# A change to a kernel

A Trainium2 kernel in raw Bass. Each change is traced through the code before it is run; then its result is given, and at the end why.

## The inputs

From the reference program:

~~~python
D_MODEL = 1024
BATCH = 1
SEQ = 256
DEPTH = 1
HEAD_DIM = 64
MIX_WIDTH = D_MODEL
A_WIDTH = D_MODEL // 4
A_HEADS = A_WIDTH // HEAD_DIM
A_DK = HEAD_DIM
A_DV = HEAD_DIM
B_WIDTH = D_MODEL // 2
B_BLOCKS = B_WIDTH // HEAD_DIM
B_CONV = 4
LRU_C = 8.0
C_WIDTH = MIX_WIDTH - A_WIDTH - B_WIDTH
C_HEADS = C_WIDTH // HEAD_DIM
C_DV = HEAD_DIM
C_DK = C_DV // 2
C_GATE_RANK = 16
C_GATE_NORM = 16.0
CHUNK = 64
D_FF = 2688
FFN_CONV = 3
EPS = 1e-6
F_FLOOR = 1e-20
IN_SIZES = (A_HEADS * A_DK, A_HEADS * A_DK, A_HEADS * A_DV, A_HEADS * A_DV,
            B_WIDTH, B_WIDTH,
            C_HEADS * C_DK, C_HEADS * C_DK, C_WIDTH, C_WIDTH, C_GATE_RANK)
IN_SPLITS = tuple(int(s) for s in np.cumsum(IN_SIZES)[:-1])
IN_COLS = int(sum(IN_SIZES))
DEPTH_2 = 2
BLK = 128
GRID_W = 64
WIN_HEADS = 4
WIN_KV_HEADS = 2
WINDOW = 128
MLA_HEADS = 4
MLA_Q_RANK = 256
MLA_KV_RANK = 128
MLA_NOPE = 64
MLA_ROPE = 32
MLA_V = 64
AX_HEADS = 4
AX_KV_HEADS = 2
DIFF_HEADS = 4
DIFF_QK = 32
def setup_inputs(seed=0):
    out = dict(first_inputs(seed))
    for name, value in second_inputs(seed + 1).items():
        if name != "x":
            out[name + "_2"] = value
    return out
def setup_inputs(seed=0):
    import zlib
    import numpy as np
    out = dict(_drawn_inputs(seed))
    spreads = {}
    factors = {'hgrn_norm': 3.765,
     'rg_b_a': 8.0,
     'rg_b_x': 4.866,
     'gla_b_gate': 4.128,
     'gla_norm': 3.719,
     'win_sink_2': 8.0,
     'mla_q_norm_2': 8.0,
     'mla_kv_norm_2': 8.0,
     'ax_q_norm_2': 8.0,
     'ax_k_norm_2': 8.0,
     'diff_subln_2': 8.0}
    for name, (base, spread) in spreads.items():
        noise = np.random.default_rng([zlib.crc32(name.encode()), seed]).standard_normal(out[name].shape)
        drawn = base * np.exp(spread * noise) if base else spread * noise
        out[name] = jnp.asarray(drawn.astype(out[name].dtype))
    for name, factor in factors.items():
        out[name] = (out[name] * factor).astype(out[name].dtype)
    return out
~~~

## The kernel

This version passes the check below. Parts that the changes do not touch are left out, as marked.

~~~python
from contextlib import ExitStack
import numpy as np
import concourse.bass as bass
from concourse import mybir
from concourse.alu_op_type import AluOpType as ALU
F32 = mybir.dt.float32
BF16 = mybir.dt.bfloat16
I32 = mybir.dt.int32
F32R = mybir.dt.float32r
ACT = mybir.ActivationFunctionType
X = mybir.AxisListType.X
P = 128
S = 256
M = S // P
D = 1024
KD = D // P
HALF = 512
# ... lines 18 to 25 left out
LEVELS = [1, 2, 4, 8, 16, 32, 64, 128]
LEV_N = len(LEVELS) + 1
# ... lines 28 to 44 left out
WCOLS = 256
# ... lines 46 to 49 left out
PWIN_V, PAX_V, PAX_Q, PAX_K, PKR, PDF_V = 0, 128, 256, 512, 640, 672
BESIDE = [(c, z) for c in range(5, len(IN2_CHUNKS)) for z in range(2)]
FFN_TILES = [FT1] + [FT2] * (2 * LAYERS)
# ... lines 53 to 58 left out
CHUNKS = ([("t", 0, j) for j in range(len(T_ORDER))] + [("tok", 0, j) for j in range(len(TOK_ORDER))]
# ... lines 60 to 64 left out
CHUNK_NO = {c: i for i, c in enumerate(CHUNKS)}
# ... lines 66 to 71 left out
UNITS = [(kind, m, pr) for kind in KINDS for m in range(M) for pr in range(4 if kind == "dif" else 2)]
# ... lines 73 to 110 left out
        self.sem, self.n, self.at, self.counted = sem, 0, {}, False
    def one(self, event=None, by=1):
        self.n += by
        self.at[event] = self.n
        return by
# ... lines 116 to 122 left out
def program(nc, A, C, out):
    ctx = ExitStack()
    with ctx:
        def sb(name, shape, dt=F32):
            return ctx.enter_context(nc.sbuf_tensor(name, shape, dt))
        bank = [ctx.enter_context(nc.psum_tensor(f"bank{i}", [P, HALF], F32)) for i in range(8)]
        signals = []
        def signal(name):
            signals.append(Signal(ctx.enter_context(nc.semaphore(name))))
            return signals[-1]
        own_v, own_a, own_p = signal("vector_own"), signal("scalar_own"), signal("pool_own")
# ... lines 134 to 141 left out
        wt_high, wt_low_v, wt_low_p = signal("weights_high"), signal("weights_low_vector"), signal("weights_low_pool")
        dn_high, dn_low = signal("down_high"), signal("down_low")
        t_done, tok_done = signal("feature_product_done"), signal("token_product_done")
# ... lines 145 to 153 left out
        h_high, h_low = signal("h_high"), signal("h_low")
        cleared_p, first_cols_turned, first_cols_ok = signal("cleared"), signal("mix_gain_transposed"), signal("mix_gain_copied")
        cols_turned, cols_ok = signal("columns_transposed"), signal("columns_copied")
        t_copied_v, t_copied_a = signal("features_copied_vector"), signal("features_copied_scalar")
        tok_copied_a = signal("tokens_copied_scalar")
# ... lines 159 to 161 left out
        dist_in, decay_ok, q_decayed, k_decayed = signal("distance_done"), signal("decay_done"), signal("q_decayed"), signal("k_decayed")
        scored, selected, o_done = signal("scores_done"), signal("scores_selected"), signal("heads_done")
# ... lines 164 to 169 stand in the diff
            "lru_remainder", "lru_root", "lru_gelu", "lru_input", "lru_state", "lru_out", "lru_high"))
        proj_v, proj_a = signal("projection_copied_vector"), signal("projection_copied_scalar")
# ... lines 172 to 176 left out
        qk_turned, qk_copied = signal("qk_transposed"), signal("qk_copied")
# ... lines 178 to 181 left out
        hi_gu = [sb(f"hi_gu{i}", [P, KD * WCOLS], F32R) for i in range(2)]
        lo_gu = [sb(f"lo_gu{i}", [P, KD * WCOLS], F32R) for i in range(2)]
# ... lines 184 to 187 left out
        xTh, xTl = xT[:, :, 0, :], xT[:, :, 1, :]
# ... lines 189 to 192 left out
        proj = sb("proj", [P, M, IN2])
# ... lines 194 to 204 left out
        zeros = sb("zeros", [P, HALF], BF16)
# ... lines 206 to 245 left out
        ig = proj[:, :, 0:D]
        gq, gk, lf = c(3, S), c(3, S), c(3, S)
        cum = c(2, 3, S)
        dd, ee = c(3 * S), c(3 * S)
        qs = c(2, 3, S)
        ks = c(2, 3, S)
# ... lines 252 to 264 left out
        gbt, ra, xc, gi = g4[:, 0:4, :], g4[:, 4:8, :], b4[:, 0:4, :], b4[:, 4:8, :]
# ... lines 266 to 268 left out
        e3 = ee.rearrange("p (a b) -> p a b", a=3)
        z2, a2, z3 = dd[:, 0:S], dd[:, S:2 * S], dd[:, 2 * S:3 * S]
        def xp(b):
            return xpv[:, b // 2, b % 2, :]
        def col(name, i=0, count=1):
            return par1[:, PAR_AT[name] + i:PAR_AT[name] + i + count]
# ... lines 275 to 294 left out
        SCALE_A, SCALE_B, SCALE_C, SCALE_D = HD ** -0.5, (NOPE + ROPE) ** -0.5, HD ** -0.5, 32 ** -0.5
# ... lines 296 to 312 left out
        def copied_views(b, l, c, m):
            dst, src = proj[:, m, TOKENS2[c]:TOKENS2[c] + width_of(CHUNK_NO["in2", l, c])], b[:, 0:width_of(CHUNK_NO["in2", l, c])]
            if c == 0:
                dst = dst.rearrange("p (b a d) -> p b a d", b=2, a=2)
                src = src.rearrange("p (a b d) -> p b a d", a=2, b=2)
            return dst, src
# ... lines 319 to 325 stand in the diff
        def third_place(c):
            return CHUNKS[c][0] != "in2" and CHUNKS[c][2] == 2
        def high_of(c):
            return (hi_out2 if third_place(c) else hi_out3) if outside_ring(c) else hi_gu[c % 2]
# ... lines 330 to 344 left out
        def split_views(tensors, c):
            kind, _, j = CHUNKS[c]
# ... lines 347 to 373 left out
        def tile_no(f, j):
            return FFN_FIRST[f] + j
        def downs_after(f, j):
            return [j + 2] if j + 2 < FFN_TILES[f] else []
        def wait_low(eng, c):
            s = wt_low_p if c in low_by_pool else wt_low_v
            eng.wait_ge(s.sem, s[c])
# ... lines 381 to 401 left out
        NORMS = [(1.0, EPS1, False, None), (1.0, EPS1, False, ("out", 0)), (1.0, EPS1, False, ("ffn", 0))]
# ... lines 403 to 405 left out
        LAST = len(NORMS) - 1
# ... lines 407 to 533 left out
        def pool_program(pool):
            def weights_low(c):
                pool.wait_ge(wt_high.sem, wt_high[c])
                for staged, high, low in split_views([st_gu[c % 2], high_of(c), low_of(c)], c):
                    i = pool.tensor_tensor(low, staged, high.bitcast(F32), ALU.subtract)
                i.then_inc(wt_low_p.sem, wt_low_p.one(c))
            for g in range(2):
                pool.memset(wab[g], 0.0).then_inc(cleared_p.sem, cleared_p.one("gates" if g == 1 else None))
            pool.memset(ones[:, :], 1.0).then_inc(cleared_p.sem, cleared_p.one("ones"))
            pool.memset(zeros[:, :], 0.0).then_inc(cleared_p.sem, cleared_p.one("zeros"))
            pool.memset(xpv, 0.0).then_inc(cleared_p.sem, cleared_p.one("xp"))
            weights_low(0)
# ... lines 546 to 565 stand in the diff
                pool.tensor_tensor(sil[:, m, :], sil[:, m, :], gain_bc, ALU.mult).then_inc(gate_gained.sem, gate_gained.one(m))
            def axial_gains(l, m):
# ... lines 568 to 572 left out
            def rotate(m, a, b_, cosv, sinv, heads, event=None):
# ... lines 574 to 583 left out
                last = pool.tensor_tensor(b_, b_, t1, ALU.add)
# ... lines 585 to 618 left out
        def tensor_program(pe):
            def mm3(o, lhs, rhs, start, stop, **kw):
                pe.matmul(o, lhs[0], rhs[0], start=start, stop=False, **kw)
                pe.matmul(o, lhs[0], rhs[1], start=False, stop=False, **kw)
                return pe.matmul(o, lhs[1], rhs[0], start=False, stop=stop, **kw)
            def turn(src, event, m):
                for q in range(2):
                    if isinstance(event, int):
                        pe.wait_ge(normed_v.sem, normed_v[event, m, q])
# ... lines 628 to 633 stand in the diff
            def first_norm():
                for j in range(KD // 2):
# ... lines 636 to 640 left out
                    for z in range(2):
                        for m in range(M):
# ... lines 643 to 655 stand in the diff
                ms_ = slice(m * P, (m + 1) * P)
                wait_low(pe, c)
                for k in range(KD):
# ... lines 659 to 661 left out
                i.then_inc(tok_done.sem, tok_done.one((c, m)))
# ... lines 663 to 665 left out
            def gate_up(f, j, event=None):
                g, c = tile_no(f, j), CHUNK_NO["ffn", f, j]
                gate, up = bank[4 + g % 2], bank[6 + g % 2]
                hv, lv = pair_view(high_of(c), c), pair_view(low_of(c), c)
                wait_low(pe, c)
                for w, b, done in ((0, gate, gate_done), (1, up, up_done)):
                    for k in range(KD):
# ... lines 673 to 675 left out
                        pe.matmul(b[:, :], hv[:, w, k, :], xT[:, k, :, :].rearrange("p a b -> p (a b)"), start=k == 0, stop=k == KD - 1,
                                  skip_group_check=True)
# ... lines 678 to 686 left out
            def gate_up_tokens(f, j, m, event=None, turned=None):
                g, c = tile_no(f, j), CHUNK_NO["ffn", f, j]
                o = bank[(4, 6)[m] + g % 2][:, 0:S].rearrange("p (w n) -> p w n", w=2)
                hv, lv = pair_view(high_of(c), c), pair_view(low_of(c), c)
# ... lines 691 to 698 left out
                done = tok_gate_up if m == 0 else up_done
                i.then_inc(done.sem, done.one(g))
            def down(f, j, m):
                g, last = tile_no(f, j), j == FFN_TILES[f] - 1
# ... lines 703 to 706 left out
                for h in range(2):
                    hs, ts = slice(h * HALF, (h + 1) * HALF), slice(m * P, (m + 1) * P)
                    i = mm3(bank[2 * m + h][:, :], (actTh[:, t, ts], actTl[:, t, ts]), (hi_dn[t][:, hs], lo_dn[t][:, hs]),
                            j == 0, last, skip_group_check=True)
                if last:
                    i.then_inc(sum_done.sem, sum_done.one((f, m)))
                elif m == 1:
                    i.then_inc(down_done.sem, down_done.one(g))
# ... lines 715 to 726 stand in the diff
                    turn_products(tile_no(f, 1))
                    down(f, 0, 1)
# ... lines 729 to 734 left out
                    for j in tail:
                        down(f, j, m)
# ... lines 737 to 748 stand in the diff
            pe.wait_ge(t_copied_v.sem, t_copied_v["q0"])
            t_block(2, 0, 4)
            pe.wait_ge(t_copied_a.sem, t_copied_a["q1"])
            t_block(2, 1, 5)
            pe.wait_ge(t_copied_v.sem, t_copied_v["f0"])
# ... lines 754 to 758 left out
            i.then_inc(t_done.sem, t_done.one((3, 0)))
            pe.wait_ge(t_copied_a.sem, t_copied_a["lr"])
# ... lines 761 to 763 left out
            def chunk(j):
                c = 4 + j
                if j < 4:
                    for z in range(2):
                        if j == 0:
                            if z == 1:
                                pe.wait_ge(z_in.sem, z_in[0])
                        else:
                            pe.wait_ge(t_copied_a.sem, t_copied_a[c - 1, z])
                        t_block(c, z, 6 + z)
# ... lines 774 to 794 stand in the diff
                for b in range(4):
                    for r, (head, _, _, _) in enumerate(BANK_HEADS[b]):
                        v0 = (head * HD) if head < 4 else 512 + (head - 4) * HD
                        i = pe.matmul(bank[6 + m][:, head * HD:(head + 1) * HD], scoreT[:, part, BANK_SLOT[b] + r, :], ig[:, vt, v0:v0 + HD],
                                      start=(part == 0), stop=(part != 1), skip_group_check=True)
# ... lines 800 to 810 stand in the diff
            chunk(0)
            pe.wait_ge(t_copied_v.sem, t_copied_v["q2"])
            pe.wait_ge(t_copied_a.sem, t_copied_a["k2"])
            pe.wait_ge(forget_in.sem, forget_in[0])
            for lev in range(LEV_N):
# ... lines 816 to 836 stand in the diff
                cn = CHUNK_NO["out", 0, j]
                hv, lv = cols_view(high_of(cn), cn), cols_view(low_of(cn), cn)
# ... lines 839 to 843 left out
                if blocks[-1] == KD - 1:
                    i.then_inc(tok_done.sem, tok_done.one((cn, m)))
# ... lines 846 to 856 left out
            for m in range(M):
                for j in range(2):
                    out_part(m, j, (0, 1, 6, 7))
                for j in range(2, 4):
                    token_half(CHUNK_NO["out", 0, j], m, bank[2 * m + 1][:, (j % 2) * WCOLS:(j % 2 + 1) * WCOLS])
            ffn(0, 1, n)
            def first_projections(l):
# ... lines 864 to 870 stand in the diff
                token_half(c, 1, bank[1][:, 0:WCOLS], i)
                token_half(c + 1, 1, bank[3][:, 0:width_of(c + 1)])
            def mixers(l):
                i = 3 + 3 * l
                def half(c, z):
                    cn = CHUNK_NO["in2", l, c]
                    if c == 2:
                        pe.wait_ge(h_low.sem, h_low[i, 1, z])
# ... lines 879 to 883 left out
                    hv, lv = cols_view(high_of(cn), cn), cols_view(low_of(cn), cn)
# ... lines 885 to 888 left out
                def axial_turn(w):
# ... lines 890 to 894 left out
                    for b in range(2 - w):
                        for m in range(M):
                            src = proj[:, m, PAX_Q + b * P:PAX_Q + (b + 1) * P] if w == 0 else proj[:, m, PAX_K:PAX_K + P]
# ... lines 898 to 925 left out
                        pe.wait_ge(rotated.sem, rotated["mla", l, 1])
                        pe.wait_ge(up_kv_copied.sem, up_kv_copied[l, 1])
                    else:
                        pe.wait_ge(qk_copied.sem, qk_copied[(l, "mla", w, 0) if p0 else (l, "mla", 0, 2)])
# ... lines 930 to 933 left out
                    t.then_inc(qk_turned.sem, qk_turned.one((l, "mla", w, p0)))
# ... lines 935 to 951 left out
                        pe.wait_ge(qk_copied.sem, qk_copied[l, "mla", 1, 2])
# ... lines 953 to 1011 left out
                        pe.wait_ge(qk_copied.sem, qk_copied[l, "mla", 1, 2])
# ... lines 1013 to 1015 left out
                def out_part(m, j, q):
                    cn = CHUNK_NO["out2", l, j]
                    hv, lv = cols_view(high_of(cn), cn), cols_view(low_of(cn), cn)
# ... lines 1019 to 1024 left out
                    if q == 1:
                        p.then_inc(tok_done.sem, tok_done.one((cn, m)))
# ... lines 1027 to 1032 left out
                half(4, 1)
                units = len(UNITS)
# ... lines 1035 to 1040 stand in the diff
                        half(*BESIDE[s])
                    if s < units:
# ... lines 1043 to 1077 left out
        def scalar_program(act):
            def weights_high(c):
                act.wait_ge(wt_loaded[c % 2].sem, wt_loaded[c % 2][c])
                used = before_in_ring(c)
                if used is not None and used >= 0:
                    wait_used(act, used)
                for staged, high in split_views([st_gu[c % 2], high_of(c)], c):
                    i = act.activation(high, staged, ACT.Copy)
                i.then_inc(wt_high.sem, wt_high.one(c))
# ... lines 1087 to 1091 left out
            def turned_high(event, m, quads=(0, 1)):
                for q in quads:
                    act.wait_ge(h_turned.sem, h_turned[event, m, q])
                    act.activation(hT_quad(xTh, m, q), turn_bank(event, m, q)[:, :].rearrange("p (a b) -> p a b", a=4), ACT.Copy).then_inc(
                        h_high.sem, h_high.one((event, m, q)))
# ... lines 1097 to 1115 left out
            def deviation(i, m):
# ... lines 1117 to 1125 left out
                act.wait_ge(var_done.sem, var_done[i, m])
                act.activation(sd[:, m:m + 1], ms[:, m:m + 1], ACT.Sqrt, scale=1.0 / D).then_inc(dev_done.sem, dev_done.one((i, m)))
# ... lines 1128 to 1139 stand in the diff
                    weights_high(CHUNK_NO["ffn", f, j])
                turned_high(i, 0)
                deviation(i, 1)
                turned_high(i, 1)
            def first_downs(f):
                if f % 2 == 0:
                    last = CHUNK_NO["out" if f == 0 else "out2", 0 if f == 0 else (f - 2) // 2, 3]
                    act.wait_ge(tok_done.sem, tok_done[last, 1])
                for j in range(2):
                    down_weights_high(tile_no(f, j))
            def ffn(f):
# ... lines 1151 to 1153 left out
                for m in range(M):
                    for g in range(tile_no(f, 0), tile_no(f, by_tokens)):
                        done = tok_gate_up if m == 0 else up_done
# ... lines 1157 to 1224 left out
            act.activation(a2, a2, ACT.Exp, scale=-1.0).then_inc(own_a.sem, own_a.one())
            act.wait_ge(own_a.sem, own_a.n)
            act.activation(a2, a2, ACT.Ln, bias=1.0).then_inc(z_log.sem, z_log.one(0))
            act.activation(lf[:, 0:2, :], lf[:, 0:2, :], ACT.Ln).then_inc(forget_log.sem, forget_log.one(0))
            act.wait_ge(cleared_p.sem, cleared_p["xp"])
            def decays(lev):
                act.wait_ge(dist_in.sem, dist_in[lev])
                act.activation(dd, dd, ACT.Abs).then_inc(own_a.sem, own_a.one())
                act.wait_ge(own_a.sem, own_a.n)
                if lev > 1:
# ... lines 1235 to 1253 stand in the diff
                    act.wait_ge(lru_gated.sem, lru_gated[g, pair])
                    for b in (2 * pair, 2 * pair + 1):
                        i = act.activation(dst[:, b, :], bank[6 + pair][:, (b % 2) * S:(b % 2 + 1) * S], ACT.Sigmoid, bias=col(bias, b))
                    i.then_inc(lru_gate_ok.sem, lru_gate_ok.one((g, pair)))
            def head_squares(m, part, sq):
                act.wait_ge(o_done.sem, o_done[m, part])
                if m == 0:
# ... lines 1261 to 1290 stand in the diff
                    i.then_inc(own_a.sem, own_a.one())
# ... lines 1292 to 1299 stand in the diff
            act.activation(xTh[:, 2:6, :], gi, ACT.Copy).then_inc(lru_high.sem, lru_high.one(0))
            head_squares(1, 2, dd)
            act.wait_ge(head_var.sem, head_var[0])
            act.activation(hrs, hsum, ACT.Sqrt).then_inc(head_dev.sem, head_dev.one(0))
            act.wait_ge(gate_gained.sem, gate_gained[1])
            weights_high(CHUNK_NO["out", 0, 2])
            for j, dst in enumerate((0, 1, 6, 7)):
                act.wait_ge(heads_turned.sem, heads_turned[j])
                act.activation(xTh[:, dst, :], bank[4 + j][:, 0:S], ACT.Copy).then_inc(heads_high.sem, heads_high.one(j))
# ... lines 1309 to 1314 left out
            def mixers(l):
                def project(c, z):
                    cn, b = CHUNK_NO["in2", l, c], (bank[(0, 2)[c] + z] if c < 2 else bank[6 + z])
                    done = t_done if c in FEATURES2 else tok_done
                    act.wait_ge(done.sem, done[cn, z])
                    if c not in FEATURES2:
                        dst, src = copied_views(b, l, c, z)
# ... lines 1322 to 1401 left out
        def vector_program(dve):
            def weights_low(c):
                if c in low_by_pool:
                    return
                dve.wait_ge(wt_high.sem, wt_high[c])
                for staged, high, low in split_views([st_gu[c % 2], high_of(c), low_of(c)], c):
                    i = dve.tensor_tensor(low, staged, high.bitcast(F32), ALU.subtract)
                i.then_inc(wt_low_v.sem, wt_low_v.one(c))
# ... lines 1410 to 1413 left out
            def own():
                dve.wait_ge(own_v.sem, own_v.n)
# ... lines 1416 to 1420 left out
            def add(i, m, h):
                xs = x[:, m, h * HALF:(h + 1) * HALF]
                wait_summed(dve, i, m, h)
                dve.scalar_tensor_tensor(out=xs, in0=xs, scalar=NORMS[i][0], in1=bank[2 * m + h][:, :], op0=ALU.mult, op1=ALU.add,
                                         accum_out=row_sum[:, m, h:h + 1]).then_inc(x_added.sem, x_added.one((i, m, h)))
# ... lines 1426 to 1476 left out
            def norm_behind_out(i, f):
                for h in range(2):
                    add(i, 0, h)
# ... lines 1480 to 1490 stand in the diff
                    turned_low(i, 0)
                turned_low(i, 1)
                if not f:
                    weights_low(CHUNK_NO["ffn", f, 1])
# ... lines 1495 to 1578 left out
            dve.reciprocal(lbt, lb).then_inc(own_v.sem, own_v.one())
            own()
            dve.tensor_tensor(lbt, lb, lbt, ALU.mult).then_inc(own_v.sem, own_v.one())
            own()
            dve.tensor_tensor(lb, lbt, lbt, ALU.subtract).then_inc(own_v.sem, own_v.one())
# ... lines 1584 to 1590 stand in the diff
            weights_low(3)
            dve.wait_ge(t_done.sem, t_done[2, 0])
            dve.tensor_scalar(gq[:, 2, :], bank[4][:, 0:S], 32 ** -0.5, None, ALU.mult).then_inc(t_copied_v.sem, t_copied_v.one("q2"))
# ... lines 1594 to 1596 left out
            for b in range(2):
                dve.tensor_scalar(gk[:, b, :], gk[:, b, :], oml[:, b:b + 1], None, ALU.mult)
                dve.tensor_scalar(lf[:, b, :], ee[:, b * S:(b + 1) * S], oml[:, b:b + 1], lb[:, b:b + 1], ALU.mult, ALU.add).then_inc(
                    own_v.sem, own_v.one())
# ... lines 1601 to 1618 left out
            def decays(lev):
# ... lines 1620 to 1622 left out
                if lev == 1:
                    dve.wait_ge(cum_ok.sem, cum_ok[0])
# ... lines 1625 to 1635 stand in the diff
                bk, c0 = (2 * pr + b, 0) if b < 2 else (2 + b, 0 if both else pr * P)
                if both:
                    o = scoreT[:, 0:2, sl, :]
                    p3 = bank[bk][:, 0:2 * P].rearrange("p (a b) -> p a b", a=2)
                    w = 2
                else:
                    o = scoreT[:, dst, sl:sl + w, :]
                    p3 = bank[bk][:, c0:c0 + w * P].rearrange("p (a b) -> p a b", a=w)
                dve.wait_ge(scored.sem, scored[lev, pr if not both else 1])
                if lev:
                    dve.wait_ge(selected.sem, selected[lev - 1, 3])
                if lev == 0:
                    i = dve.tensor_tensor(o, p3, bc(ident[:, :], 1, w), ALU.mult)
                elif dst == 2:
                    i = dve.tensor_copy(o, p3)
                else:
# ... lines 1652 to 1662 stand in the diff
                        k.then_inc(own_v.sem, own_v.one())
                    else:
                        k.then_inc(lru_conv.sem, lru_conv.one(b))
            def head_sums(m, sq):
# ... lines 1667 to 1694 stand in the diff
                        rm = ra[:, 2 * m:2 * m + 2, :]
                        k = dve.scalar_tensor_tensor(out=rm, in0=rm, scalar=1.0, in1=xpv[:, m, :, 0:S], op0=ALU.add, op1=ALU.mult)
# ... lines 1697 to 1709 stand in the diff
            dve.wait_ge(head_dev.sem, head_dev[0])
            dve.reciprocal(hrs, hrs).then_inc(own_v.sem, own_v.one())
            own()
            dve.wait_ge(gate_gained.sem, gate_gained[1])
            for m in range(M):
                o3 = o_tok[:, m, 0:HALF]
                dve.tensor_tensor(o3.rearrange("p (h d) -> p h d", d=HD), bank[6 + m][:, :].rearrange("p (h d) -> p h d", d=HD),
                                  bc(hrs[:, m, :], 2, HD), ALU.mult).then_inc(own_v.sem, own_v.one())
# ... lines 1718 to 1728 left out
            def mixers(l):
                def project(c, z):
                    cn, b = CHUNK_NO["in2", l, c], (bank[(0, 2)[c] + z] if c < 2 else bank[6 + z])
                    done = t_done if c in FEATURES2 else tok_done
# ... lines 1733 to 1933 left out
~~~

## The check

Each version is built for the chip and then run in the instruction-level simulator with its race detector on. The run must end, and the outputs must be finite and agree with the reference within bounds. A version can fail by a data race, a semaphore race, a deadlock, NaN or inf, wrong values, a read of memory that it has not written, or a refusal by the build. The simulator fills memory that was never written with NaN and refuses most reads of bytes that still belong to an earlier tile.

## Change 1, to the kernel above

~~~diff
--- before.py
+++ after.py
@@ -164,6 +164,7 @@
         heads_squared, gate_silu, gate_gained = signal("heads_squared"), signal("gate_silu"), signal("gate_gained")
         head_var, head_dev, heads_ok, heads_turned, heads_high, mix_low = (signal(n) for n in (
             "head_variance", "head_deviation", "heads_normed", "heads_transposed", "heads_high", "mix_low"))
+        lru_tap = signal("rglru_last_tap")
         lru_conv, lru_gated, lru_gate_ok, lru_gx, lru_tanh, lru_square = (signal(n) for n in (
             "lru_conv", "lru_gate_products", "lru_gates", "lru_gated_x", "lru_tanh", "lru_square"))
         lru_rem, lru_root, lru_gelu, lru_u, lru_state, lru_out, lru_high = (signal(n) for n in (
@@ -319,7 +320,7 @@
         def wait_projected(eng, l, c, z):
             s = proj_a if by_scalar(c, z) else proj_v
             eng.wait_ge(s.sem, s[l, c, z])
-        low_by_pool = {CHUNK_NO["t", 0, 0]}
+        low_by_pool = {CHUNK_NO["t", 0, 0], CHUNK_NO["out", 0, 0]}
         def outside_ring(c):
             kind, _, j = CHUNKS[c]
             return kind in ("out", "out2") and j >= 2 or kind == "in2" and j == 2
@@ -546,20 +547,16 @@
             def k_factors(lev):
                 z = lev % 2
                 pool.wait_ge(decay_ok.sem, decay_ok[lev])
+                if lev < LEV_N - 1:
+                    pool.wait_ge(wt_low_v.sem, wt_low_v[lev + 4])
+                else:
+                    pool.wait_ge(lru_rem.sem, lru_rem[0])
                 if lev > 2:
                     pool.wait_ge(scored.sem, scored[lev - 2, 1])
                 pool.tensor_tensor(ks[:, z], gk, e3, ALU.mult).then_inc(k_decayed.sem, k_decayed.one(lev))
-            for lev in range(1, LEV_N):
+            for lev in range(2, LEV_N):
                 k_factors(lev)
-                if lev == 6:
-                    pool.wait_ge(lru_gate_ok.sem, lru_gate_ok[1, 1])
-                    pool.tensor_tensor(gi, gi, xc, ALU.mult).then_inc(lru_gx.sem, lru_gx.one(0))
-            pool.wait_ge(lru_root.sem, lru_root[0])
-            pool.wait_ge(lru_gx.sem, lru_gx[0])
-            pool.tensor_tensor(ra, ra, gi, ALU.mult).then_inc(lru_u.sem, lru_u.one(0))
-            pool.wait_ge(lru_state.sem, lru_state[3])
-            pool.wait_ge(lru_gelu.sem, lru_gelu[0])
-            pool.tensor_tensor(gi, gi, gbt, ALU.mult).then_inc(lru_out.sem, lru_out.one(0))
+            weights_low(12)
             pool.wait_ge(mask_loaded.sem, mask_loaded["all"])
             for m in range(M):
                 pool.wait_ge(gate_silu.sem, gate_silu[m])
@@ -628,6 +625,9 @@
                     for k in range(4 * q, 4 * q + 4):
                         t = pe.transpose(turn_bank(event, m, q)[:, (k % 4) * P:(k % 4 + 1) * P], src[:, m, k * P:(k + 1) * P], ident[:, :])
                     t.then_inc(h_turned.sem, h_turned.one((event, m, q)))
+            def fill(b, count):
+                for _ in range(count):
+                    pe.matmul(bank[b][:, :], zeros[:, 0:P], zeros[:, :], start=True, stop=True, skip_group_check=True)
             def wait_h(event, m, k):
                 if k % 4 == 0:
                     pe.wait_ge(h_low.sem, h_low[event, m, k // 4])
@@ -643,13 +643,24 @@
                             t = pe.transpose(bank[4 + j][:, z * S + m * P:z * S + (m + 1) * P], n[:, m, (2 * j + z) * P:(2 * j + z + 1) * P], ident[:, :])
                     t.then_inc(h_turned.sem, h_turned.one((0, j)))
             def t_block(c, z, b, first=False):
-                wait_low(pe, c)
-                for k in range(KD):
-                    if first and k % 2 == 0:
-                        pe.wait_ge(h_low.sem, h_low[0, k // 2])
-                    i = mm3(bank[b][:, 0:S], (hi_gu[c % 2][:, :].rearrange("p (k n) -> p k n", k=KD)[:, k, z * P:(z + 1) * P],
-                                              lo_gu[c % 2][:, :].rearrange("p (k n) -> p k n", k=KD)[:, k, z * P:(z + 1) * P]),
-                            (xTh[:, k, :], xTl[:, k, :]), k == 0, k == KD - 1)
+                hv, lv = (t_[c % 2][:, :].rearrange("p (k n) -> p k n", k=KD)[:, :, z * P:(z + 1) * P] for t_ in (hi_gu, lo_gu))
+                if first:
+                    pe.wait_ge(wt_high.sem, wt_high[c])
+                    for k in range(KD):
+                        if k % 2 == 0:
+                            pe.wait_ge(h_high.sem, h_high[0, k // 2])
+                        pe.matmul(bank[b][:, 0:S], hv[:, k, :], xTh[:, k, :], start=k == 0, stop=False)
+                    for k in range(KD):
+                        if k % 2 == 0:
+                            pe.wait_ge(h_low.sem, h_low[0, k // 2])
+                        pe.matmul(bank[b][:, 0:S], hv[:, k, :], xTl[:, k, :], start=False, stop=False)
+                    wait_low(pe, c)
+                    for k in range(KD):
+                        i = pe.matmul(bank[b][:, 0:S], lv[:, k, :], xTh[:, k, :], start=False, stop=k == KD - 1)
+                else:
+                    wait_low(pe, c)
+                    for k in range(KD):
+                        i = mm3(bank[b][:, 0:S], (hv[:, k, :], lv[:, k, :]), (xTh[:, k, :], xTl[:, k, :]), k == 0, k == KD - 1)
                 i.then_inc(t_done.sem, t_done.one((c, z)))
             def token_half(c, m, o, event=None):
                 hv, lv = cols_view(high_of(c), c), cols_view(low_of(c), c)
@@ -715,12 +726,18 @@
             def ffn(f, i, src):
                 tail = range(FFN_TILES[f] - TAIL, FFN_TILES[f])
                 turn(src, i, 0)
+                idle = 6 + tile_no(f, 0) % 2
+                fill(idle, 4)
                 if f == 0:
+                    fill(idle, 6)
                     turn(src, i, 1)
+                    fill(idle, 5)
                 else:
                     gate_up_tokens(f, 0, 0, i)
                     gate_up_tokens(f, 1, 0)
+                    fill(idle, 1)
                     turn(src, i, 1)
+                    fill(idle, 4)
                     gate_up_tokens(f, 0, 1, i)
                     gate_up_tokens(f, 1, 1, turned=tile_no(f, 0))
                     down(f, 0, 0)
@@ -737,12 +754,14 @@
             pe.wait_ge(ident_loaded.sem, ident_loaded[0])
             pe.wait_ge(mix_gain_loaded.sem, mix_gain_loaded[0])
             pe.transpose(bank[0][:, 0:8], rows[0:8, :], ident[0:8, 0:8]).then_inc(first_cols_turned.sem, first_cols_turned.one(0))
+            pe.wait_ge(cleared_p.sem, cleared_p["zeros"])
+            fill(2, 5)
             first_norm()
             pe.wait_ge(rows_loaded.sem, rows_loaded["all"])
             pe.wait_ge(first_cols_ok.sem, first_cols_ok[0])
             pe.transpose(bank[0][:, 0:N_PAR], rows[0:N_PAR, :], ident[0:N_PAR, 0:N_PAR])
             pe.transpose(bank[0][:, P:P + 4 * FT1], rows2[0:4 * FT1, :], ident[0:4 * FT1, 0:4 * FT1]).then_inc(cols_turned.sem, cols_turned.one(0))
-            t_block(0, 0, 4, first=True)
+            t_block(0, 0, 1, first=True)
             t_block(0, 1, 5)
             t_block(1, 0, 6)
             t_block(1, 1, 7)
@@ -774,21 +793,24 @@
                 else:
                     if j == 4:
                         pe.wait_ge(t_copied_a.sem, t_copied_a[c - 1, 1])
-                    elif j == 5:
-                        pe.wait_ge(lru_gate_ok.sem, lru_gate_ok[1, 1])
+                    elif j in (5, 6):
+                        pe.wait_ge(lru_gate_ok.sem, lru_gate_ok[6 - j, 1])
                     else:
                         pe.wait_ge(tok_copied_a.sem, tok_copied_a[c - 1, 1])
                     token_chunk(c, lambda m: bank[6 + m][:, 0:WCOLS])
             def slot_of(b, r, pr):
                 return (2 * pr + b, r * P) if b < 2 else (2 + b, pr * P)
-            def scores(lev, pr, kt, qt):
+            def scores(lev, pr, kt, qt, narrow=(False, True)):
                 qq, kk = (gq, gk) if lev == 0 else (qs[:, lev % 2], ks[:, lev % 2])
                 for b, r in ((0, 0), (1, 0), (0, 1), (1, 1), (0, 2), (2, 0), (1, 2), (3, 0)):
+                    if (r == 2 or b >= 2) not in narrow:
+                        continue
                     head, base, rws, blk = BANK_HEADS[b][r]
                     bk, c0 = slot_of(b, r, pr)
                     i = pe.matmul(bank[bk][:, c0:c0 + P], kk[base:base + rws, blk, kt * P:(kt + 1) * P],
                                   qq[base:base + rws, blk, qt * P:(qt + 1) * P], start=True, stop=True)
-                i.then_inc(scored.sem, scored.one((lev, pr)))
+                if narrow[-1]:
+                    i.then_inc(scored.sem, scored.one((lev, pr)))
             def outputs(m, part, vt):
                 if part == 1:
                     pe.matmul(bank[6 + m][:, :], zeros[:, 0:P], zeros[:, :], start=True, stop=False, skip_group_check=True)
@@ -800,11 +822,8 @@
                 i.then_inc(o_done.sem, o_done.one((m, part)))
             def lru_gates(g):
                 for pair in range(2):
-                    if g == 0:
-                        pe.wait_ge(lru_conv.sem, lru_conv[3])
-                        pe.wait_ge(tok_copied_a.sem, tok_copied_a[8, pair])
-                    else:
-                        pe.wait_ge(lru_gate_ok.sem, lru_gate_ok[0, pair])
+                    pe.wait_ge(lru_conv.sem, lru_conv[3])
+                    pe.wait_ge(tok_copied_a.sem, tok_copied_a[9 - g, pair])
                     for b in (2 * pair, 2 * pair + 1):
                         i = pe.matmul(bank[6 + pair][:, (b % 2) * S:(b % 2 + 1) * S], wab[g][:, b, :], xc[:, b, :], start=True, stop=True)
                     i.then_inc(lru_gated.sem, lru_gated.one((g, pair)))
@@ -816,21 +835,25 @@
                 if lev:
                     pe.wait_ge(q_decayed.sem, q_decayed[lev])
                     pe.wait_ge(k_decayed.sem, k_decayed[lev])
+                if 0 < lev < LEV_N - 1:
                     pe.wait_ge(selected.sem, selected[lev - 1, 3])
                 if lev < LEV_N - 1:
                     scores(lev, 0, 0, 0)
                     scores(lev, 1, 1, 1)
                 else:
-                    scores(lev, 0, 0, 1)
                     pe.wait_ge(tok_copied_a.sem, tok_copied_a[11, 1])
-                    pe.wait_ge(cleared_p.sem, cleared_p["zeros"])
+                    fill(7, 4)
+                    pe.wait_ge(selected.sem, selected[lev - 1, 1, 0])
+                    scores(lev, 0, 0, 1, (False,))
+                    fill(7, 3)
+                    pe.wait_ge(selected.sem, selected[lev - 1, 3])
+                    scores(lev, 0, 0, 1, (True,))
                     outputs(0, 0, 0)
                     outputs(1, 1, 1)
                 if lev + 1 < 8:
                     chunk(lev + 1)
-                if lev == 3:
-                    lru_gates(0)
-                    lru_gates(1)
+                if lev in (3, 4):
+                    lru_gates(4 - lev)
             pe.wait_ge(selected.sem, selected[LEV_N - 1, 3])
             outputs(1, 2, 0)
             def out_part(m, j, blocks):
@@ -864,7 +887,9 @@
                 i = 3 + 3 * l
                 c = CHUNK_NO["in2", l, 0]
                 turn(x, i, 0)
+                fill(7, 4)
                 token_half(c, 0, bank[0][:, 0:WCOLS], i)
+                fill(7, 3)
                 turn(x, i, 1)
                 pe.wait_ge(x_added.sem, x_added[i, 1, 0])
                 token_half(c + 1, 0, bank[2][:, 0:width_of(c + 1)])
@@ -1035,6 +1060,10 @@
                 for s in range(units + 1):
                     if s + 2 < units and s % 2 == 0:
                         logits(s + 2)
+                    if s >= 13:
+                        if s == 13:
+                            pe.wait_ge(qk_copied.sem, qk_copied[l, "mla", 1, 2])
+                        fill(5, 2)
                     if s >= 1:
                         weighted(s - 1)
                     if s < len(BESIDE):
@@ -1128,12 +1157,14 @@
             def norm(i):
                 for m in range(M):
                     deviation(i, m)
-                    if i != LAST:
-                        turned_high(i, m)
-                    if m == 0 and i % 3 == 0:
+                    if m == 0 and i != LAST:
+                        turned_high(i, 0)
+                    if m == 1 and i % 3 == 0:
                         l = (i - 3) // 3
                         act.wait_ge(sum_done.sem, sum_done[1 + 2 * l, 1])
                         weights_high(CHUNK_NO["in2", l, 2])
+                    if m == 1 and i != LAST:
+                        turned_high(i, 1)
             def norm_behind_out(i, f):
                 deviation(i, 0)
                 for j in range(2):
@@ -1235,19 +1266,21 @@
                     act.wait_ge(q_decayed.sem, q_decayed[lev - 1])
                     act.wait_ge(k_decayed.sem, k_decayed[lev - 1])
                 act.activation(ee, dd, ACT.Exp, scale=-1.0).then_inc(decay_ok.sem, decay_ok.one(lev))
-            def chunk(j):
+            def half_chunk(j, z):
                 c = 4 + j
                 if j < 4:
-                    for z in range(2):
-                        b = 2 * (j % 2) + z
-                        act.wait_ge(t_done.sem, t_done[c, z])
-                        act.activation(xp(b)[:, 3:3 + S] if j < 2 else gbt[:, b, :], bank[6 + z][:, 0:S], ACT.Copy).then_inc(
-                            t_copied_a.sem, t_copied_a.one((c, z)))
+                    b = 2 * (j % 2) + z
+                    act.wait_ge(t_done.sem, t_done[c, z])
+                    act.activation(xp(b)[:, 3:3 + S] if j < 2 else gbt[:, b, :], bank[6 + z][:, 0:S], ACT.Copy).then_inc(
+                        t_copied_a.sem, t_copied_a.one((c, z)))
                 else:
-                    for m in range(M):
-                        act.wait_ge(tok_done.sem, tok_done[c, m])
-                        act.activation(ig[:, m, (j - 4) * 256:(j - 3) * 256], bank[6 + m][:, 0:WCOLS], ACT.Copy).then_inc(
-                            tok_copied_a.sem, tok_copied_a.one((c, m)))
+                    act.wait_ge(tok_done.sem, tok_done[c, z])
+                    act.activation(ig[:, z, (j - 4) * 256:(j - 3) * 256], bank[6 + z][:, 0:WCOLS], ACT.Copy).then_inc(
+                        tok_copied_a.sem, tok_copied_a.one((c, z)))
+            def last_tap(b):
+                act.wait_ge(t_copied_a.sem, t_copied_a[4 + b // 2, 1])
+                act.activation(xc[:, b, :], xp(b)[:, 3:3 + S], ACT.Identity, scale=col("rg_conv_w", 12 + b), bias=col("rg_conv_b", b)).then_inc(
+                    lru_tap.sem, lru_tap.one(b))
             def lru_gates(g):
                 dst, bias = ((ra, "rg_b_a"), (gi, "rg_b_x"))[g]
                 for pair in range(2):
@@ -1261,30 +1294,41 @@
                     act.wait_ge(q_decayed.sem, q_decayed[LEV_N - 1])
                     act.wait_ge(k_decayed.sem, k_decayed[LEV_N - 1])
                 act.activation(sq[:, 0:HALF], bank[6 + m][:, :], ACT.Square).then_inc(heads_squared.sem, heads_squared.one(m))
+            for z in range(2):
+                half_chunk(0, z)
             decays(1)
-            chunk(0)
             for lev in range(LEV_N):
                 if lev == LEV_N - 1:
-                    head_squares(0, 0, ee)
                     for m in range(M):
                         act.activation(sil[:, m, :].rearrange("p (a b) -> p a b", a=2),
                                        ig[:, m, :].rearrange("p (a b) -> p a b", a=4)[:, 1:4:2, :], ACT.Silu).then_inc(gate_silu.sem, gate_silu.one(m))
+                    act.preload_act_table(ACT.Sqrt)
+                    head_squares(0, 0, ee)
+                else:
+                    weights_high(lev + 6)
+                if lev + 1 < 8:
+                    half_chunk(lev + 1, 0)
                 if lev + 2 < LEV_N:
                     decays(lev + 2)
-                if lev < LEV_N - 1:
-                    weights_high(lev + 6)
+                if lev == 6:
+                    act.wait_ge(lru_rem.sem, lru_rem[0])
+                    act.activation(ra, ra, ACT.Sqrt).then_inc(lru_root.sem, lru_root.one(0))
                 if lev + 1 < 8:
-                    chunk(lev + 1)
+                    half_chunk(lev + 1, 1)
+                if lev < 2:
+                    for b in (2 * lev, 2 * lev + 1):
+                        last_tap(b)
                 if lev == 3:
-                    lru_gates(0)
                     lru_gates(1)
                 if lev == 4:
+                    lru_gates(0)
                     act.wait_ge(lru_gate_ok.sem, lru_gate_ok[0, 1])
                     act.wait_ge(softplus_ok.sem, softplus_ok[0])
                     act.wait_ge(lru_conv.sem, lru_conv[3])
                     for b in range(4):
                         i = act.activation(xp(b)[:, 0:S], ra[:, b, :], ACT.Tanh, scale=spl[:, b:b + 1])
                     i.then_inc(lru_tanh.sem, lru_tanh.one(0))
+                if lev == 5:
                     act.wait_ge(lru_gx.sem, lru_gx[0])
                     for b in range(4):
                         i = act.activation(aa[:, b, :], ra[:, b, :], ACT.Exp, scale=spl[:, b:b + 1])
@@ -1292,8 +1336,6 @@
                     act.wait_ge(own_a.sem, own_a.n)
                     act.activation(ra, aa, ACT.Square).then_inc(lru_square.sem, lru_square.one(0))
                 if lev == 6:
-                    act.wait_ge(lru_rem.sem, lru_rem[0])
-                    act.activation(ra, ra, ACT.Sqrt).then_inc(lru_root.sem, lru_root.one(0))
                     act.activation(gbt, gbt, ACT.Gelu_apprx_tanh).then_inc(lru_gelu.sem, lru_gelu.one(0))
             act.wait_ge(lru_out.sem, lru_out[0])
             act.wait_ge(tok_done.sem, tok_done[11, 1])
@@ -1480,11 +1522,11 @@
                 centre(i, 0)
                 normalize(i, 0)
                 weights_low(CHUNK_NO["ffn", f, 0])
-                add(i, 1, 0)
                 if f:
                     turned_low(i, 0)
                     weights_low(CHUNK_NO["ffn", f, 1])
-                add(i, 1, 1)
+                for h in range(2):
+                    add(i, 1, h)
                 centre(i, 1)
                 normalize(i, 1)
                 if not f:
@@ -1584,7 +1626,7 @@
             own()
             dve.tensor_scalar(oml, lb, -1.0, 1.0, ALU.mult, ALU.add).then_inc(lb_ok.sem, lb_ok.one(0))
             dve.wait_ge(t_done.sem, t_done[0, 0])
-            dve.tensor_copy(gq[:, 0, :], bank[4][:, 0:S]).then_inc(t_copied_v.sem, t_copied_v.one("q0"))
+            dve.tensor_copy(gq[:, 0, :], bank[1][:, 0:S]).then_inc(t_copied_v.sem, t_copied_v.one("q0"))
             weights_low(2)
             dve.wait_ge(t_done.sem, t_done[1, 0])
             dve.tensor_copy(zf[:, 0, :], bank[6][:, 0:S]).then_inc(t_copied_v.sem, t_copied_v.one("f0"))
@@ -1625,11 +1667,11 @@
                 else:
                     dve.wait_ge(decay_ok.sem, decay_ok[lev - 1])
                 dve.tensor_tensor(dd.rearrange("p (n w) -> p n w", w=2 * s_), cw, mid, ALU.subtract).then_inc(dist_in.sem, dist_in.one(lev))
-            def q_factors(lev):
+            def factors(lev, src, dst, done):
                 dve.wait_ge(decay_ok.sem, decay_ok[lev])
                 if lev > 2:
                     dve.wait_ge(scored.sem, scored[lev - 2, 1])
-                dve.tensor_tensor(qs[:, lev % 2], gq, e3, ALU.mult).then_inc(q_decayed.sem, q_decayed.one(lev))
+                dve.tensor_tensor(dst[:, lev % 2], src, e3, ALU.mult).then_inc(done.sem, done.one(lev))
             def select(lev, b, pr, dst, both=False):
                 w = len(BANK_HEADS[b])
                 sl = BANK_SLOT[b]
@@ -1652,11 +1694,10 @@
                     i = dve.copy_predicated(o, bc(mk[:, lev - 1, :], 1, w), p3)
                 i.then_inc(selected.sem, selected.one((lev, b) if b >= 2 else (lev, b, pr)))
             def conv_block(b):
-                dve.wait_ge(t_copied_a.sem, t_copied_a[4 + b // 2, 1])
-                dve.tensor_scalar(xc[:, b, :], xp(b)[:, 3:3 + S], col("rg_conv_w", 12 + b), col("rg_conv_b", b), ALU.mult, ALU.add).then_inc(
-                    own_v.sem, own_v.one())
+                dve.wait_ge(lru_tap.sem, lru_tap[b])
                 for tap in range(3):
-                    own()
+                    if tap:
+                        own()
                     k = dve.scalar_tensor_tensor(out=xc[:, b, :], in0=xp(b)[:, tap:tap + S], scalar=col("rg_conv_w", 4 * tap + b),
                                                  in1=xc[:, b, :], op0=ALU.mult, op1=ALU.add)
                     if tap < 2:
@@ -1667,28 +1708,24 @@
                 dve.wait_ge(heads_squared.sem, heads_squared[m])
                 dve.tensor_reduce(hsum[:, m, :], sq[:, 0:HALF].rearrange("p (h d) -> p h d", d=HD), X, ALU.add).then_inc(own_v.sem, own_v.one())
             decays(1)
-            q_factors(1)
             for lev in range(LEV_N):
                 last = lev == LEV_N - 1
-                if last:
-                    head_sums(0, ee)
+                for pr in range(1 if last else 2):
+                    for b in range(2):
+                        select(lev, b, pr, 2 if last else pr)
+                for b in (2, 3):
+                    select(lev, b, 0, 2 if last else 0, both=not last)
+                if lev == 0:
+                    factors(1, gq, qs, q_decayed)
+                    factors(1, gk, ks, k_decayed)
                 if lev + 2 < LEV_N:
                     decays(lev + 2)
-                for b in range(2):
-                    select(lev, b, 0, 2 if last else 0)
-                if lev + 2 < LEV_N:
-                    q_factors(lev + 2)
-                if not last:
-                    for b in range(2):
-                        select(lev, b, 1, 1)
-                for b in (2, 3):
-                    select(lev, b, 0, 2 if last else 0, both=not last)
-                if not last:
-                    weights_low(lev + 6)
-                if lev in (1, 2):
-                    conv_block(2 * lev - 2)
-                    conv_block(2 * lev - 1)
-                if lev == 5:
+                for b in {1: (0,), 2: (1, 2), 3: (3,)}.get(lev, ()):
+                    conv_block(b)
+                if lev == 4:
+                    dve.wait_ge(lru_gate_ok.sem, lru_gate_ok[1, 1])
+                    dve.tensor_tensor(gi, gi, xc, ALU.mult).then_inc(lru_gx.sem, lru_gx.one(0))
+                if lev == 6:
                     dve.wait_ge(lru_square.sem, lru_square[0])
                     dve.wait_ge(lru_tanh.sem, lru_tanh[0])
                     for m in range(M):
@@ -1697,13 +1734,25 @@
                     k.then_inc(own_v.sem, own_v.one())
                     own()
                     dve.tensor_scalar(ra, ra, -1.0, 2.0 ** -116, ALU.mult, ALU.max).then_inc(lru_rem.sem, lru_rem.one(0))
-                if lev == 7:
+                if lev < 6:
+                    weights_low(lev + 6)
+                if lev + 2 < LEV_N:
+                    factors(lev + 2, gq, qs, q_decayed)
+                if lev == 6:
+                    dve.wait_ge(lru_root.sem, lru_root[0])
+                    dve.wait_ge(lru_gx.sem, lru_gx[0])
+                    dve.tensor_tensor(ra, ra, gi, ALU.mult).then_inc(lru_u.sem, lru_u.one(0))
+                if lev >= 7:
                     dve.wait_ge(lru_u.sem, lru_u[0])
-                    dve.wait_ge(lru_square.sem, lru_square[0])
-                    for b in range(4):
+                    for b in ((0,), (1, 2, 3))[lev - 7]:
                         dve.tensor_tensor_scan(gi[:, b, :], aa[:, b, :], ra[:, b, :], 0.0, ALU.mult, ALU.add).then_inc(lru_state.sem, lru_state.one(b))
+            dve.wait_ge(lru_gelu.sem, lru_gelu[0])
+            dve.wait_ge(lru_state.sem, lru_state[3])
+            dve.tensor_tensor(gi, gi, gbt, ALU.mult).then_inc(lru_out.sem, lru_out.one(0))
+            head_sums(0, ee)
             dve.wait_ge(lru_high.sem, lru_high[0])
             dve.tensor_tensor(xTl[:, 2:6, :], gi, xTh[:, 2:6, :].bitcast(F32), ALU.subtract).then_inc(mix_low.sem, mix_low.one("lru"))
+            weights_low(13)
             head_sums(1, dd)
             own()
             dve.tensor_scalar(hsum, hsum, 1.0 / HD, EPS1, ALU.mult, ALU.add).then_inc(head_var.sem, head_var.one(0))
~~~

### Trace

1. Hunks in order.
- New semaphore `lru_tap`. `low_by_pool` gains chunk `("out",0,0)`.
- Pool: `k_factors` gains waits on `wt_low_v`/`lru_rem` and starts at lev 2. Three recurrence products leave Pool, and `weights_low(12)` is added.
- PE: `fill` writes zero products to banks 2, 5, 6/7 and 7. The first `t_block` is split into three passes and goes to bank 1 instead of 4.
- PE: scores of the last level are split in two. Gate products are done as g=1 after lev 3 and g=0 after lev 4.
- ACT: `norm` and the chunk copies are reordered. `last_tap` writes `xc`, silu comes before `head_squares`, and a Sqrt preload is added.
- DVE: `norm_behind_out`, `factors`, conv, recurrence products, scans and `weights_low(13)` are reordered. q0 is read from bank 1.

2. Chunk numbering. `c = 4 + j` makes j=0..3 chunks 4..7 and j=4..7 chunks 8..11, so `out` 0 is 12. DVE now does `weights_low(lev + 6)` for lev 0..5, chunks 6..11. Pool does 12 and DVE does 13 at the end. `wait_low` picks the semaphore from `low_by_pool`, so 12 is awaited on `wt_low_p`. Each chunk is covered once.

3. First block. Could bank 1 be live? Before it the PE writes bank 0 (turned columns), bank 2 (fill) and banks 4..7 (turned x). Bank 4 may still be read for the low halves, which bank 1 avoids. All four `h_low` waits pass before `t_block(0,1,5)`. DVE reads `bank[1][:, 0:S]` for q0, and PE waits `t_copied_v["q0"]` before scoring reaches bank 1. The sum starts at k=0 of the first pass and stops at k=7 of the third, 24 matmuls in one group. The low weights are read only after `wait_low`. The (0,j) keys of `h_high` are set in lines not shown. Closed on the printed lines.

4. `zeros` is BF16, memset by Pool. The new wait on `cleared_p["zeros"]` stands before `fill(2,5)`, so removing the later wait loses nothing.

5. Fills in `ffn`. The idle bank is 6 + tile_no%2, which is the up bank, or the m=1 token bank, of the first tile. Could a transpose still sit there? `turn_bank` is not shown. In `first_projections` bank 2 is written right after `turn(x,i,1)` with no `h_low` wait for m=1, so that event does not turn into bank 2. There the bank 7 fills all come before `turn(..,1)`, and a later transpose simply overwrites them. In `ffn` a fill follows turn 1; whether it hits a transpose depends on the unseen map. The final sum banks 2m+h are free by then and suit as turn banks. Not decidable further.

6. Mixer fill of bank 5 from s=13 waits `qk_copied[l,"mla",1,2]`, a key also used by existing waits. Other users of bank 5 are in left-out lines.

7. Decay chain, lev 0. ACT does chunk 4 halves, then decays(1). PE `chunk(0)` needs `z_in[0]` and low 4, neither shown to depend on decays. DVE selects lev 0, then `factors(1, gq..)` and `factors(1, gk..)`, each after `decay_ok[1]`. Block 2 of `gk` comes from ACT; `select(0)` waited `scored[0,..]`, and PE had waited `k2`. DVE then does decays(2), `weights_low(6)` (ACT `weights_high(6)` is first in lev 0) and factors(2). ACT decays(2) waits q and k of 1, then `dist_in[2]`. No cycle.

8. `k_decayed` now has increments from DVE (lev 1) and Pool (2..8). Can Pool's increment meet the wait for lev 1? `k_factors(2)` waits `wt_low_v[6]`, issued on DVE after factors(1) in its in-order queue. So DVE's increment comes first. The count of event 1 is 1 only if vector's program is counted before Pool's; if Pool were counted first it would be 8 and PE would stop at lev 1. The emission order is left out. This is the sharpest risk.

9. Middle trips. At lev 3 DVE selects, does decays(5), then `conv_block(3)`, whose tap came from ACT in lev 1. PE after `chunk(4)` waits `lru_conv[3]` and `tok_copied_a[8, pair]`; ACT copied both halves of chunk 8 before its `lru_gates(1)`. At lev 4 `chunk(5)` waits `lru_gate_ok[1,1]`, and gates 0 wait `tok_copied_a[9,..]`. At lev 5 `chunk(6)` waits `lru_gate_ok[0,1]`. PE and ACT both take g=1 first, so counts agree.

10. DVE `gi*xc` in lev 4 waits `lru_gate_ok[1,1]`. ACT's exp into `aa` in lev 5 waits `lru_gx`, and PE's read of `xc` for g=0 is over by `lru_gate_ok[0,1]`. Square then feeds the remainder on DVE in lev 6.

11. Lev 6. DVE: select, decays(8), waits square and tanh, writes `lru_rem`, factors(8), waits `lru_root`. ACT: `weights_high(12)` (chunk 10 used in PE lev 5), half of 11, decays(8), waits `lru_rem`, Sqrt. DVE's `dist_in[8]` precedes its lru waits, so ACT is not blocked. Pool `k_factors(8)` waits `decay_ok[8]` and `lru_rem`; both arrive.

12. Scans. b=0 in lev 7 and 1..3 in lev 8, after `lru_u`; `aa` and square were awaited in lev 6. `lru_out` waits `lru_gelu` and `lru_state[3]`. ACT then writes the high half, and DVE the low half after `lru_high`.

13. Last level. PE waits `tok_copied_a[11,1]` before filling bank 7. `selected[7,1,0]` frees pr 0 of banks 0 and 1, and the first four products use them. The rest follow `selected[7,3]`, and `scored` is incremented only in that second call. `outputs` begin after it. Bank 7 is restarted by the zero matmul with `start=True`, which by the Trainium skill's PSUM page clears the bank's written bits over the quadrants.

14. Silu now precedes the `o_done` wait. Whether `sil` overlays a live buffer is in left-out lines; `ig` is complete through ACT's own copies. `xc` is likewise written earlier, after `dist_in[2]`; its overlay is not shown.

15. Conv. `last_tap` computes scale*x+bias with Identity, which matches the DVE form. DVE waits `lru_tap[b]` and then `own()` between taps. Zero padding is covered by ACT's wait on `cleared_p["xp"]`.

16. ACT `norm` moves `weights_high` of in2 chunk 2 behind `deviation(i,1)`. If DVE split that chunk between the two halves a cycle would arise; the DVE lines are left out. In `norm_behind_out`, `turned_low(i,0)` needs no ACT work that waits for DVE's `add(i,1,h)`. Tails: `head_sums(0, ee)` and `(1, dd)` both precede `own()`.

17. No printed line yields a fault. The riskiest new access is the DVE write of `ks[:, 1]` with its `k_decayed` increment. It is ordered before Pool's by `pool.wait_ge(wt_low_v.sem, wt_low_v[lev + 4])`. The forecast is a pass, with a deadlock from event numbering as the main alternative.

Verdict before the run: it passes the check (chance of passing: 66 in 100).

### Result

The version failed with a data race.

~~~text
RaceCondition: Single-core race (core 0)
READ(proj) without proper synchronization with prior op WRITE(proj) which is Activation instruction #96, but this READ is only synchronized with Activation instructions through #93.
Prior Instruction I-9101 : ACT Activation wait:S[token_product_done]>=8 out=[dt.float32@proj_set+2976:[[4416, 128], [1, 256]]] in=[dt.float32@bank7_set:[[512, 128], [1, 256]], 0, 1, 0] func=ActivationFunctionType.Copy  update:S[tokens_copied_scalar]++1
Current Instruction I-9107 : ACT Activation out=[dt.float32@n_set+1536:[[2048, 128], [1, 512]]] in=[dt.float32@proj_set+2464:[[4416, 128], [512, 2], [1, 256]], 0, 1, 0] func=ActivationFunctionType.Silu  update:S[gate_silu]++1
~~~

## Trying a fix

The message concerns two Activation instructions. The prior one, #96, copies bank 7 into `proj` at +2976 and raises `tokens_copied_scalar`: it is the second half of chunk 11, `ig[:, 1, 768:1024]`. The current one is the Silu for `m == 1`, which reads two 256-column blocks 512 apart from +2464, so the second starts at +2976. "Through #93" fits the wait on `own_a` in `decays(8)`: Exp, Sqrt and this copy come after that Abs. Formerly `head_squares(0, 0, ee)` stood first; its wait on `o_done[0, 0]` follows the PE's wait on `tok_copied_a[11, 1]`. The change moved the Silu ahead of it, and step 14 took issue order for completion. A repair must supply that completion wait before the Silu loop, keeping the new order. The printed `last_tap`, Square and Sqrt already wait for their inputs.

~~~diff
--- before.py
+++ after.py
@@ -1300,4 +1300,5 @@
             for lev in range(LEV_N):
                 if lev == LEV_N - 1:
+                    act.wait_ge(tok_copied_a.sem, tok_copied_a[11, 1])
                     for m in range(M):
                         act.activation(sil[:, m, :].rearrange("p (a b) -> p a b", a=2),
~~~

`tok_copied_a[11, 1]` is the last count of its semaphore, so it covers every copy into `ig` that either Silu reads. The copy stands in trip 6 of the same queue, before the wait, so no cycle and no count changes arise. The remaining risk is a fault hidden behind this one: the early write of `sil`, or the later fills of banks 5, 6 and 7, whose other users are partly left out. That keeps the chance well below certain. Chance of passing: 77 in 100.

The patched version passed the check.

The run confirms that this wait removes the reported race and that nothing later fails the check; it was not run on a chip. The patch cures the fault and keeps Silu ahead of `head_squares(0, 0, ee)`. It gives up only the start of the `m == 0` Silu before the z=1 copy is complete, which that Silu does not read. So the wait did not have to stand before the whole loop, as was said before the run: only the `m == 1` Silu needs it. The rest of the change stands, and no other printed place needs the same mend.

## Why change 1 failed

The deciding rule comes from the message: the checker does not take ScalarE's queue order as completion of an earlier compute instruction. Before the change, the `o_done` wait carried that completion by way of the PE.

The Trainium skill's VectorE page agrees that a same-engine read-after-write needs a semaphore, but reports that one intervening op removed the stale read in its DVE measurements. Here Gelu, the copy of `weights_high(13)` and the first Silu intervene on ScalarE, so harm on a chip is doubtful and not settled.

The trace in hindsight. Step 14 went wrong. It says "`ig` is complete through ACT's own copies", which takes ScalarE issue order as completion. It noticed that Silu now precedes the `o_done` wait, yet did not list what that wait had carried. It could have looked for another wait between the z=1 copy and Silu: the last `own_a` wait is in `decays(8)`, before that copy, and `weights_high(13)` waits on loads and, likely, an earlier use of the ring.

Step 7 also reversed one order, without effect on its conclusion: ACT's `decays(lev)` waits `dist_in[lev]` first, and only after the Abs and the `own_a` wait does it wait `q_decayed[lev - 1]` and `k_decayed[lev - 1]`.

Step 8 called the `k_decayed` numbering the sharpest risk. The patched version keeps those lines and passes, so the numbering holds. Step 17 then named the `ks[:, 1]` write as the riskiest access and found no fault in the printed lines; the risky access was Silu's read of `ig`.

To carry over. When an instruction is moved ahead of a call that begins with a cross-engine wait, list every earlier access that this wait ordered before it, writes by the same engine included. For each one that touches the same SBUF bytes as the moved instruction, where at least one of the two writes, find another wait or an explicit drain ahead of the moved instruction that cannot pass until that access is complete.
